# A change to a kernel

A Trainium2 kernel in Tile for eight cores. Each change is traced through the code before it is run; then its result is given, and at the end why.

## The inputs

From the reference program:

~~~python
D_MODEL = 1024
BATCH = 1
SEQ = 256
DEPTH = 2
N_A = DEPTH // 2
N_B = DEPTH - N_A
N_DENSE = (DEPTH + 1) // 2
N_MOE = DEPTH // 2
MEM_LEN = 256
HEAD_DIM = 64
MEM_HEADS = 4
MEM_DIM = MEM_HEADS * HEAD_DIM
MIX_DIM = D_MODEL - MEM_DIM
GLA_HEADS = 4
GLA_DV = MIX_DIM // GLA_HEADS
GLA_DK = GLA_DV // 2
GLA_KDIM = GLA_HEADS * GLA_DK
GLA_GATE_RANK = 16
GLA_GATE_NORM = 16.0
GLA_CHUNK = 64
DIFF_HEADS = MIX_DIM // (2 * HEAD_DIM)
DIFF_VDIM = 2 * HEAD_DIM
Q_BLOCK = 128
ROPE_THETA = 10000.0
FFN_DENSE = 2816
N_EXPERTS = 8
TOP_K = 2
FFN_EXPERT = 3584
MOE_BLOCK = 256
EPS = 1e-6
A_SPLITS = (GLA_KDIM, 2 * GLA_KDIM, 2 * GLA_KDIM + MIX_DIM, 2 * GLA_KDIM + 2 * MIX_DIM,
            2 * GLA_KDIM + 2 * MIX_DIM + GLA_GATE_RANK)
W_IN_A = 2 * GLA_KDIM + 2 * MIX_DIM + GLA_GATE_RANK + MEM_DIM
W_IN_B = MIX_DIM + MEM_DIM
kernel_name = "yoco_gla_diffattn_moe_memory"
_drawn_inputs = setup_float32
def setup_float32(seed: int = 0) -> dict:
    key = jax.random.key(0)
    ks = list(jax.random.split(key, 32))
    it = iter(ks)
    def normal(shape, scale):
        return jax.random.normal(next(it), shape, jnp.float32) * scale
    def w(shape, fan_in):
        return normal(shape, fan_in ** -0.5)
    def gain(shape):
        return 1.0 + normal(shape, 0.02)
    return {
        "x": normal((BATCH, SEQ, D_MODEL), 1.0),
        "mem": normal((BATCH, MEM_LEN, D_MODEL), 1.0),
        "g_mix": gain((DEPTH, D_MODEL)),
        "g_ffn": gain((DEPTH, D_MODEL)),
        "w_mem_kv": w((DEPTH, D_MODEL, 2 * MEM_DIM), D_MODEL),
        "w_out": w((DEPTH, D_MODEL, D_MODEL), D_MODEL),
        "w_in_a": w((N_A, D_MODEL, W_IN_A), D_MODEL),
        "w_gk_up": w((N_A, GLA_GATE_RANK, GLA_KDIM), GLA_GATE_RANK),
        "b_gk": normal((N_A, GLA_KDIM), 0.01),
        "g_gla": gain((N_A, GLA_DV)),
        "g_kv": gain((D_MODEL,)),
        "w_kv": w((D_MODEL, 2 * MIX_DIM), D_MODEL),
        "w_in_b": w((N_B, D_MODEL, W_IN_B), D_MODEL),
        "lambda_q1": normal((N_B, HEAD_DIM), 0.1),
        "lambda_k1": normal((N_B, HEAD_DIM), 0.1),
        "lambda_q2": normal((N_B, HEAD_DIM), 0.1),
        "lambda_k2": normal((N_B, HEAD_DIM), 0.1),
        "g_subln": gain((N_B, DIFF_VDIM)),
        "w_dense_gate": w((N_DENSE, D_MODEL, FFN_DENSE), D_MODEL),
        "w_dense_up": w((N_DENSE, D_MODEL, FFN_DENSE), D_MODEL),
        "w_dense_down": w((N_DENSE, FFN_DENSE, D_MODEL), FFN_DENSE),
        "w_router": w((N_MOE, D_MODEL, N_EXPERTS), D_MODEL),
        "w_exp_gate": w((N_MOE, N_EXPERTS, D_MODEL, FFN_EXPERT), D_MODEL),
        "w_exp_up": w((N_MOE, N_EXPERTS, D_MODEL, FFN_EXPERT), D_MODEL),
        "w_exp_down": w((N_MOE, N_EXPERTS, FFN_EXPERT, D_MODEL), FFN_EXPERT),
        "g_final": gain((D_MODEL,)),
    }
def setup_float32(seed=0):
    import zlib
    import numpy as np
    out = dict(_drawn_inputs(seed))
    spreads = {}
    factors = {'b_gk': 8.0, 'g_kv': 3.203, 'g_subln': 2.723, 'g_final': 2.809}
    for name, (base, spread) in spreads.items():
        noise = np.random.default_rng([zlib.crc32(name.encode()), seed]).standard_normal(out[name].shape)
        drawn = base * np.exp(spread * noise) if base else spread * noise
        out[name] = __import__('jax').numpy.asarray(drawn.astype(out[name].dtype))
    for name, factor in factors.items():
        out[name] = (out[name] * factor).astype(out[name].dtype)
    return out
def setup_inputs():
    return {k: jnp.asarray(v).astype(jnp.bfloat16) for k, v in setup_float32(0).items()}
~~~

## The kernel

This version passes the check below. Parts that the changes do not touch are left out, as marked.

~~~python
import contextlib
import math
import numpy as np
import ml_dtypes
import concourse.bass as bass
from concourse import mybir
ALL = ("core_a", "core_b", "hbm")
BF = mybir.dt.bfloat16
F32 = mybir.dt.float32
F16 = mybir.dt.float16
I32 = mybir.dt.int32
ACT = mybir.ActivationFunctionType
OP = mybir.AluOpType
AX = mybir.AxisListType
ENG = mybir.EngineType
EPS = 1e-6
GROUPS = [list(range(8))]
LAMBDA_INIT = 0.8 - 0.6 * math.exp(-0.3)
ROWS, PASSES = 88, 3
K0, KN = (0, 6), (6, 2)
KS = range(8)
def input_shard_spec():
    return {
        "w_exp_gate": (None, ALL, None, None),
        "w_exp_up": (None, ALL, None, None),
        "w_exp_down": (None, ALL, None, None),
        "w_dense_gate": (None, None, ALL),
        "w_dense_up": (None, None, ALL),
        "w_dense_down": (None, ALL, None),
        "w_out": (None, None, ALL),
        "w_in_b": (None, None, ALL),
        "w_router": (None, ALL, None),
        "w_mem_kv": (None, None, ALL),
    }
def _constants():
    f = np.zeros((8, 128, 16), np.float32)
    t = np.zeros((8, 128, 512), np.float16)
    b = np.zeros((8, 128, 64), np.float32)
    inv = (10000.0 ** (-np.arange(32, dtype=np.float32) / 32)).astype(np.float32)
    ang = np.arange(256, dtype=np.float32)[:, None] * inv[None, :]
    cos = np.cos(ang).T
    sin = np.sin(ang).T
    for c in range(8):
        diff = c < 6
        if diff:
            t[c, :, 0:256] = np.concatenate([cos, cos, cos, cos], 0)
            t[c, :, 256:512] = np.concatenate([-sin, sin, -sin, sin], 0)
        else:
            t[c, :, 0:256] = 1.0
        f[c, :, 0] = c % 2
        f[c, :, 1] = float(diff)
        f[c, :, 2] = float(not diff)
        f[c, :, 4 + c] = 1.0
        for i in range(32):
            tk = 32 * c + i
            b[c, tk % 128, 32 * (tk // 128) + i] = 1.0
    return f, t, b.astype(ml_dtypes.bfloat16)
def kernel(tc, ins, outs):
    nc = tc.nc
    V, S, P, T, Y = nc.vector, nc.scalar, nc.gpsimd, nc.tensor, nc.sync
    pid = nc.partition_id()
    head = pid // 2
    half = pid % 2
    cf_np, ct_np, cb_np = _constants()
    ct_d = nc.inline_tensor(ct_np, name="cst_f16")
    cf_d = nc.inline_tensor(cf_np, name="cst_f32")
    cb_d = nc.inline_tensor(cb_np, name="cst_bf16")
    keep = contextlib.ExitStack()
    keep.enter_context(tc.manual_schedule(engines={ENG.SP, ENG.Activation, ENG.DVE, ENG.PE, ENG.Pool}))
    pc = keep.enter_context(tc.sbuf_pool(name="pc", bufs=1))
    pe = keep.enter_context(tc.sbuf_pool(name="pe", bufs=1))
    ps = keep.enter_context(tc.psum_pool(name="ps", bufs=8))
    early = contextlib.ExitStack()
    pw = early.enter_context(tc.sbuf_pool(name="pw", bufs=1))
    pt = early.enter_context(tc.sbuf_pool(name="pt", bufs=10))
    def psum(shape, dt=F32):
        return ps.tile(shape, dt, name="ps", tag="ps")
    def mm(out, lhsT, rhs, start=True, stop=True):
        return T.matmul(out, lhsT, rhs, start=start, stop=stop)
    tags = {}
    for t, names in {
        "A": "xpo mixA yR mixB", "B": "mem x1A x2A", "C": "junk0 memT yS",
        "E": "w_qm w_q1", "F": "w_v0 w_k1", "G": "w_g0 w_v1", "D": "w_du wr", "H": "wo0 wo1", "I": "xrT x2T",
    }.items():
        for n_ in names.split():
            tags[n_] = t
    def wt(name, shape, dt=BF):
        return pw.tile(shape, dt, name=name, tag=tags.get(name, name))
    def tmp(name, shape, dt=F32):
        return pt.tile(shape, dt, name=name, tag="t")
    queue = []
    def ld(out, in_, depth=0):
        i = Y.dma_start(out=out, in_=in_)
        if depth is None:
            return
        if depth and len(queue) >= depth:
            tc.add_manual_dep(i.ins, queue[-depth], mybir.DependencyInfo(
                mybir.DependencyClass.Sync, mybir.DependencyReason.DATA))
        queue.append(i.ins.name)
    def preload(name):
        S.preload_act_table_set(name)
    preload("natural_log_exp_and_others")
    wm = pc.tile([128, 512], BF, name="wm")
    V.memset(wm[:], 1.0)
    w_dg = wt("w_dg", [128, 8, 352])
    w_du = wt("w_du", [128, 8, 352])
    w_dd = wt("w_dd", [128, 3, 1024])
    xin = ins["x"]
    xpo = wt("xpo", [128, 2, 1024])
    cb = pc.tile([128, 64], BF, name="cb")
    ident = pc.tile([128, 128], BF, name="ident")
    id16 = pc.tile([128, 128], F16, name="id16")
    identf = wt("identf", [128, 128], F32)
    triu = wt("triu", [128, 128])
    dmask = wt("dmask", [128, 128])
    selk = wt("selk", [128, 128])
    causal = wt("causal", [128, 2, 256])
    ones = wm[:, 0:128]
    P.affine_select(ident[:], ones, [[1, 128]], OP.is_equal, 0.0, base=0, channel_multiplier=-1)
    P.tensor_copy(id16[:], ident[:])
    P.affine_select(triu[:], ones, [[1, 128]], OP.is_ge, 0.0, base=0, channel_multiplier=-1)
    P.tensor_copy(dmask[:], triu[:])
    P.memset(dmask[0:64, 64:128], 0.0)
    P.tensor_copy(identf[:], ident[:])
    P.memset(selk[:], 0.0)
    P.tensor_copy(selk[64:128, 0:64], ident[64:128, 64:128])
    P.memset(causal[:], 0.0)
    P.affine_select(causal[:], causal[:], [[128, 2], [-1, 256]], OP.is_ge, -1e30, base=0, channel_multiplier=1)
    ident, triu, dmask = ident[:], triu[:], dmask[:]
    cbv = cb_d[bass.ds(pid, 1), :, :].rearrange("o p f -> (o p) f")
    cf = wt("cf", [128, 16], F32)
    ct = wt("ct", [128, 512], F16)
    gst = wt("gst", [16, 128])
    gst2 = wt("gst2", [32, 128])
    wa = ins["w_in_a"][0].rearrange("(k p) n -> p k n", p=128)
    w_gk = wt("w_gk", [128, 8, 16])
    w_qm = wt("w_qm", [128, 8, 64])
    w_k0 = wt("w_k0", [128, 8, 96])
    wgk = wt("wgk", [16, 96])
    bgk = wt("bgk", [1, 96])
    mem = wt("mem", [128, 2, 1024])
    wml = wt("wml", [128, 2, 8, 64])
    w_q0 = wt("w_q0", [128, 8, 96])
    w_v0 = wt("w_v0", [128, 8, 256])
    vrow = wt("vrow", [1, 576])
    vall = wt("vall", [128, 576])
    ggla, gsub = vall[:, 0:192], vall[:, 448:576]
    lqk = vall[:, 192:448].rearrange("p (i f) -> p i f", i=4)
    w_g0 = wt("w_g0", [128, 8, 256])
    wo0 = wt("wo0", [128, 4, 2, 128])
    wod = ins["w_out"]
# ... lines 152 to 164 left out
    tiny += [(vrow[:, 192 + 64 * i:256 + 64 * i], ins[n][:, :])
             for i, n in enumerate(["lambda_q1", "lambda_k1", "lambda_q2", "lambda_k2"])]
    tiny += [(vrow[:, 448:576], ins["g_subln"][:, :]), (gst2[0:16, :], ins["g_ffn"].rearrange("l (k p) -> (l k) p", p=128)),
             (gst2[16:24, :], ins["g_kv"].rearrange("(k p) -> k p", p=128)),
             (gst2[24:32, :], ins["g_final"].rearrange("(k p) -> k p", p=128))]
    def ld_tiny(n):
        for _ in range(n):
            ld(*tiny.pop(0), None)
# ... lines 173 to 189 left out
    for w_, d_ in ((w_dg, ins["w_dense_gate"]), (w_du, ins["w_dense_up"])):
        dv = d_[0].rearrange("(k p) n -> p k n", p=128)
        for k in range(0, 8, 2):
            ld(w_[:, k:k + 2, :], dv[:, k:k + 2, :], 6 if w_ is w_dg and k < 6 else 4)
            if smalls:
                ld(*smalls.pop(0), None)
    def load_l1():
        ld(w_q1[:], ins["w_in_b"][0].rearrange("(p k) n -> p k n", k=8), 4)
        wkv = ins["w_kv"].rearrange("(p k) n -> p k n", k=8)
# ... lines 199 to 213 left out
    weg_t = pe.tile([128, 7, 8, 512], BF, name="weg")
    weg = [weg_t[:, i] for i in range(7)]
    weu = [pe.tile([128, 8, 512], BF, name="weu%d" % i) for i in range(4)]
    def ld_gu(t, d, i):
        for k in KS:
            ld(t[:, k, :], d[:, k, 512 * i:512 * i + 512], 7)
    eps = pc.tile([128, 1], F32, name="eps")
    V.memset(eps[:], EPS)
    onesf = wt("onesf", [128, 128], F32)
    V.memset(onesf[:], 1.0)
    def warm(n):
        w_ps = psum([128, 512])
        for _ in range(n):
            mm(w_ps[:], wm[:, 0:128], wm[:])
    warm(7)
    gT = pc.tile([128, 48], F32, name="gT")
    def gains(src, a, b):
        g_ps = psum([128, b - a], BF)
        T.transpose(g_ps[:], src[:], ident[0:b - a, 0:b - a])
        V.tensor_copy(gT[:, a:b], g_ps[:])
    gains(gst, 0, 16)
    n_rs = [0]
    def rstd_of(out, ss, n, scale=None):
        n_rs[0] += 1
        t = pc.tile(list(out.shape), F32, name="rs_tmp%d" % n_rs[0])
        S.activation(t[:], ss, ACT.Ln, bias=eps[0:out.shape[0], :], scale=1.0 / n if scale is None else scale)
        S.activation(out, t[:], ACT.Exp, scale=-0.5)
    def bcast_rows(rs, name, m=128):
        dg = tmp(name + "d", [128, 2, 128], F16)
        for b in range(2):
            V.tensor_scalar(dg[:, b, :], id16[:], rs[:, b:b + 1], None, OP.mult)
        o_ps = psum([m, 256])
        mm(o_ps[:], wm[:, 0:m], dg[:].rearrange("p b f -> p (b f)"))
        o = tmp(name, [m, 256])
        S.copy(o[:], o_ps[:])
        return o
    iota_i = pc.tile([128, 96], I32, name="iota_i")
    P.iota(iota_i[:], [[1, 96]], base=1, channel_multiplier=0)
    iota = pc.tile([128, 96], F32, name="iota")
# ... lines 253 to 257 left out
    r0 = wt("r0", [128, 2], F32)
    S.activation(junk0[:], xpo[:, 1, :], ACT.Square, accum_out=ss0[:, 1:2])
    S.activation(junk0[:], xpo[:, 0, :], ACT.Square, accum_out=ss0[:, 0:1])
    rstd_of(r0[:], ss0[:], 1024)
    tps = {}
    for b in (1, 0):
        tp = tps[b] = psum([128, 8, 128], BF)
        for k in KS:
            T.transpose(tp[:, k, :], xpo[:, b, 128 * k:128 * k + 128], ident)
    def hg(b):
        for k0 in (0, 4):
            V.tensor_tensor(hgT[:, k0:k0 + 4, 128 * b:128 * b + 128], tps[b][:, k0:k0 + 4, :],
                            gT[:, k0:k0 + 4].unsqueeze(2).broadcast_to([128, 4, 128]), OP.mult)
    hg(1)
    hg(0)
# ... lines 273 to 277 left out
    for b in range(2):
        tp = psum([128, 8, 128], BF)
        for k in KS:
            T.transpose(tp[:, k, :], mem[:, b, :].rearrange("p (c k) -> p k c", k=8)[:, k, :], ident)
        mts.append(tp)
    rb0 = bcast_rows(r0, "rb0", 16)
    for b in range(2):
        S.copy(memT[:, :, 128 * b:128 * b + 128], mts[b][:])
    gl_ps = psum([16, 256])
    for k in KS:
# ... lines 288 to 293 left out
    z_ps = psum([96, 256])
    mm(z_ps[:], wgk[:], gl[:], True, False)
    mm(z_ps[:], bgk[:], wm[0:1, 0:256], False, True)
    kv_ps = psum([128, 256])
    for k in KS:
# ... lines 299 to 301 left out
    ze = tmp("ze", [96, 256])
    S.activation(ze[:], za[:], ACT.Exp, scale=-1.0)
    zl = tmp("zl", [96, 256])
    S.activation(zl[:], ze[:], ACT.Ln, bias=1.0)
    kvb = wt("kvb", [128, 256], F16)
    S.copy(kvb[:], kv_ps[:])
    qm = wt("qm", [64, 128], F16)
    S.copy(qm[:], qm_ps[:])
    kT_ps = psum([96, 256])
    for k in KS:
        mm(kT_ps[:], w_k0[:, k, :], hgT[:, k, :], k == 0, k == 7)
    qT_ps = psum([96, 128])
    for k in KS:
        mm(qT_ps[:], w_q0[:, k, :], hgT[:, k, 128:256], k == 0, k == 7)
    def collect(n, *tiles):
        return tc.collective(replica_groups=GROUPS, shared_outs=list(tiles), sems=n)
    def exchange(cc, sems, pairs):
        incs = []
        for sem, (kind, dst, src, pat) in zip(sems, pairs):
            incs.append(cc.remote_dma_broadcast_einops(dst, src, remote_sem=sem, **{kind: pat},
                                                       **({"sizes": {"k": 8}} if pat is REMAP else {})))
        for sem, inc, (kind, dst, src, pat) in zip(sems, incs, pairs):
            cc.wait_inc(sem, inc, acquire=[dst])
    GATHER = "R p f -> S p R f"
    REMAP = "R (a k) f -> S (R a) k f"
    QS = 96 ** -0.5
# ... lines 328 to 335 left out
    kvm = wt("kvm", [128, 8, 256], F16)
    with collect(1, kvm[:]) as cc:
        exchange(cc, cc.sems, [("repeat", kvm[:], kvb[:], GATHER)])
    gk = tmp("gk", [96, 256])
    V.scalar_tensor_tensor(gk[:], z_ps[:], 0.0, zl[:], OP.min, OP.subtract)
    B = tmp("B", [96, 256])
    for b in (1, 0):
        V.tensor_tensor_scan(B[:, 128 * b:128 * b + 128], onesf[0:96, :], gk[:, 128 * b:128 * b + 128], 0.0, OP.mult, OP.add)
    I16 = 1.0 / 16.0
    Bo = B[:, 128:256]
    Bc = tmp("Bc", [96, 128])
    V.tensor_tensor(Bc[:].rearrange("p (c t) -> p c t", c=2), Bo.rearrange("p (c t) -> p c t", c=2),
                    B[:, 159:224:64].unsqueeze(2).broadcast_to([96, 2, 64]), OP.subtract)
    pb = wt("pb", [96, 1], F32)
    V.tensor_scalar(pb[:], B[:, 127:128], I16, None, OP.mult)
# ... lines 351 to 453 left out
    with collect(3, mixA[:], x1A[:], ssA1[:]) as cc:
        exchange(cc, cc.sems[:1], [("repeat", mixA[:], mixT[:].rearrange("p b f -> p (b f)"), GATHER)])
# ... lines 456 to 477 left out
        x1p = x1_ps[:].rearrange("p a t -> p (a t)")
        def sumsq_part(x_ps, name):
            sq = wt("sq_" + name, [128, 256])
            S.activation(sq[:], x_ps, ACT.Square)
            s_ps = psum([128, 2])
            for b in range(2):
                mm(s_ps[:, b:b + 1], sq[:, 128 * b:128 * b + 128], ones[:, 0:1])
            s_ = wt("ssp_" + name, [128, 2], F32)
            S.copy(s_[:], s_ps[:])
            return s_
# ... lines 488 to 492 left out
        exchange(cc, cc.sems[1:], [("repeat", x1A[:], x1g[:], GATHER), ("repeat", ssA1[:], ssp1[:], GATHER)])
# ... lines 494 to 512 left out
    warm(12)
    def rstd_gathered(ssA, name):
        s_ = wt("ssum_" + name, [128, 2], F32)
        V.tensor_reduce(s_[:], ssA[:].rearrange("p r b -> p b r"), AX.X, OP.add)
        r_ = wt("rs_" + name, [128, 2], F32)
        rstd_of(r_[:], s_[:], 1024)
        return r_
    rs1 = rstd_gathered(ssA1, "x1")
    M = (128, 128, 96)
# ... lines 522 to 545 left out
    y_ps = [psum([128, 2, 256]) for j in range(4)]
# ... lines 547 to 551 left out
    for j in range(4):
        if j % 2:
            S.copy(yS[:, 2 * j:2 * j + 2, :], y_ps[j][:])
        else:
            V.tensor_copy(yS[:, 2 * j:2 * j + 2, :], y_ps[j][:])
    wr = wt("wr", [128, 2, 8, 128], F16)
    for i, src in enumerate((w_qh, w_kh)):
        s4 = src[:].rearrange("p k (a b c) -> p (k a) b c", a=2, b=2)
        d4 = wr[:, i].rearrange("p k (a b c) -> p (k a) b c", a=2, b=2)
        for bb in range(2):
            S.copy(d4[:, :, bb, :], s4[:, :, 1 - bb, :])
    yR = wt("yR", [128, 8, 256], F16)
    x2A = wt("x2A", [128, 8, 256], F16)
    ssA2 = wt("ssA2", [128, 8, 2], F32)
    with collect(3, yR[:], x2A[:], ssA2[:]) as cc:
        exchange(cc, cc.sems[:1], [("rearrange", yR[:], yS[:], "R p S f -> S p R f")])
        wo1 = wt("wo1", [128, 8, 128])
        ld(wo1[:], wod[1].rearrange("(p k) n -> p k n", k=8), 7)
# ... lines 570 to 574 left out
        for a in range(2):
            sel_m = selk[64:128, :] if a == 0 else ident[64:128, :]
            mm(KM_ps[:], sel_m, kv1[64:128, a, :], a == 0, a == 1)
        KM = wt("KM", [128, 256], F16)
        V.tensor_scalar(KM[:], KM_ps[:], ism, None, OP.mult)
        VM_ps = psum([128, 2, 2, 64], F16)
        for b in range(2):
            for a in range(2):
                T.transpose(VM_ps[:, b, a, :], kv1[64:128, 2 + a, 128 * b:128 * b + 128],
                            id16[64:128, 64:128])
        VM = wt("VM", [128, 2, 128], F16)
        V.tensor_scalar(VM[:], VM_ps[:].rearrange("p b a f -> p b (a f)"), ism, None, OP.mult)
# ... lines 587 to 592 left out
        V.tensor_tensor(nlam[:], lam[:, 1:2], lam[:, 0:1], OP.subtract)
        V.tensor_scalar(nlam[:], nlam[:], -LAMBDA_INIT, isd, OP.add, OP.mult)
        V.tensor_scalar(nlam[:], nlam[:], ism, None, OP.add)
        x2_ps = psum([128, 256])
        mm(x2_ps[:], identf[:], x1T[:], True, False)
        warm(6)
        for r in KS:
            mm(x2_ps[:], ident, yR[:, r, :], False, r == 7)
        x2b = wt("x2b", [128, 256], F16)
        V.tensor_copy(x2b[:], x2_ps[:])
        ssp2 = sumsq_part(x2_ps[:], "x2")
        x2T = wt("x2T", [128, 256], F32)
        V.tensor_copy(x2T[:], x2_ps[:])
        exchange(cc, cc.sems[1:], [("repeat", x2A[:], x2b[:], REMAP), ("repeat", ssA2[:], ssp2[:], GATHER)])
    warm(9)
    def proj(w, add=None):
        o = psum([128, 256])
        for k in KS:
            mm(o[:], w[:, k, :], x2A[:, k, :], k == 0, k == 7 and add is None)
        if add is not None:
            mm(o[:], id16[:], add[:], False, True)
        return o
    ka = proj(w_kh, KM)
    kr = psum([128, 256])
# ... lines 617 to 619 left out
    rsd = wt("rsd", [128, 2], F32)
    V.tensor_scalar(rsk[:], rs2[:], isd, ism, OP.mult, OP.add)
    for k in KS:
        mm(kr[:], wr[:, 1, k, :], x2A[:, k, :], k == 0, k == 7)
# ... lines 624 to 637 left out
    V.tensor_tensor(t2[0][:], kr[:], sr[:], OP.mult)
    V.tensor_tensor(K1[:], t1[0][:], t2[0][:], OP.add)
    V.tensor_tensor(t2[1][:], qr[:], ct[:, 256:512], OP.mult)
    V.tensor_tensor(Q1[:], t1[1][:], t2[1][:], OP.add)
    v_pss = []
    for b in range(2):
        v_ps = psum([128, 128])
        for k in KS:
            mm(v_ps[:], x2A[:, k, 128 * b:128 * b + 128], w_vh[:, k, :], k == 0, False)
        mm(v_ps[:], id16[:], VM[:, b, :], False, True)
        v_pss.append(v_ps)
    V1 = wt("V1", [128, 2, 4, 64], F16)
    for b in range(2):
        v2 = v_pss[b][:].rearrange("p (h f) -> p h f", h=2)
        S.activation(V1[:, b, 0:4:3, :], v2, ACT.Copy, scale=rsk[:, b:b + 1])
        S.activation(V1[:, b, 1, :], v2[:, 1, :], ACT.Copy, scale=rsd[:, b:b + 1])
        S.activation(V1[:, b, 2, :], v2[:, 0, :], ACT.Copy, scale=rsd[:, b:b + 1])
    mx1 = wt("mx1", [128, 4], F32)
    sm1 = wt("sm1", [128, 4], F32)
    smn = wt("smn", [128, 4], F32)
    sps, pTs, p1s = {}, {}, {}
    for qb in range(2):
        for a in range(2):
            s_ps = sps[2 * qb + a] = psum([128, 256])
            mm(s_ps[:], ident, causal[:, qb, :], True, False)
    for qb in range(2):
        for a in range(2):
            s_ps = sps[2 * qb + a]
            mm(s_ps[:], Q1[64 * a:64 * a + 64, 128 * qb:128 * qb + 128], K1[64 * a:64 * a + 64, :], False, True)
            V.reduce_max(mx1[:, 2 * qb + a:2 * qb + a + 1], s_ps[:], AX.X)
        m2 = mx1[:, 2 * qb:2 * qb + 2]
        V.tensor_scalar(m2, m2, sc2[:, qb:qb + 1], -1.0, OP.mult, OP.mult)
        for a in range(2):
            n = 2 * qb + a
            p1 = p1s[n] = wt("p%d" % n, [128, 256], F16)
            S.activation(p1[:], sps[n][:], ACT.Exp, bias=mx1[:, n:n + 1], scale=sc2[:, qb:qb + 1], accum_out=sm1[:, n:n + 1])
    warm(3)
    mixT1_ps = psum([128, 2, 128], F16)
    mixT1 = wt("mixT1", [128, 2, 128], F16)
    o1s, ods, fos = {}, {}, {}
    for qb in range(2):
        for a in range(2):
            n = 2 * qb + a
            pT_ps = psum([128, 2, 128], F16)
            for b in range(2):
                T.transpose(pT_ps[:, b, :], p1s[n][:, 128 * b:128 * b + 128], id16[:])
            pT = pTs[n] = wt("pT%d" % n, [128, 2, 128], F16)
            V.tensor_copy(pT[:], pT_ps[:])
        m2 = sm1[:, 2 * qb:2 * qb + 2]
        V.reciprocal(m2, m2)
        warm(1)
        V.tensor_tensor(smn[:, qb:qb + 1], sm1[:, 2 * qb + 1:2 * qb + 2], nlam[:], OP.mult)
    for qb in range(2):
# ... lines 691 to 695 left out
    for qb in range(2):
        n = 2 * qb
        ot = tmp("ot", [128, 128])
        S.activation(ot[:], o1s[n + 1][:], ACT.Copy, scale=smn[:, qb:qb + 1])
        od = ods[qb] = tmp("od", [128, 128])
        V.scalar_tensor_tensor(od[:], o1s[n][:], sm1[:, n:n + 1], ot[:], OP.mult, OP.add)
    warm(3)
    for qb in range(2):
        sso = wt("sso%d" % qb, [128, 1], F32)
        S.activation(junk[:, 0:128], ods[qb][:], ACT.Square, accum_out=sso[:])
        fo = fos[qb] = wt("fo%d" % qb, [128, 1], F32)
        S.activation(sso[:], sso[:], ACT.Ln, bias=eps[:], scale=1.0 / 128)
        S.activation(fo[:], sso[:], ACT.Exp, scale=nh[:])
        mo = wt("mo%d" % qb, [128, 128], F16)
        V.scalar_tensor_tensor(mo[:], ods[qb][:], fo[:], gv[:], OP.mult, OP.mult)
        T.transpose(mixT1_ps[:, qb, :], mo[:], id16[:])
    V.tensor_copy(mixT1[:], mixT1_ps[:])
    x3T_ps = psum([128, 256])
    mm(x3T_ps[:], identf[:], x2T[:], True, False)
    x3t_ps = [psum([128, 128]) for b in range(2)]
    for b in range(2):
        mm(x3t_ps[b][:], x2T[:, 128 * b:128 * b + 128], identf[:], True, False)
    warm(5)
    mixB = wt("mixB", [128, 8, 256], F16)
    x3A = pc.tile([128, 8, 256], F16, name="x3A")
    lgA = wt("lgA", [128, 8, 18], F32)
    with collect(3, mixB[:], lgA[:], x3A[:]) as cc:
        exchange(cc, cc.sems[:1], [("repeat", mixB[:], mixT1[:].rearrange("p b f -> p (b f)"), REMAP)])
        for k in KS:
            mm(x3T_ps[:], wo1[:, k, :], mixB[:, k, :], False, k == 7)
        x3T = wt("x3T", [128, 256], F32)
        V.tensor_copy(x3T[:], x3T_ps[:])
        lg = wt("lg", [128, 2, 9], F32)
        for b in range(2):
            for k in KS:
                mm(x3t_ps[b][:], mixB[:, k, 128 * b:128 * b + 128], wo1[:, k, :], False, k == 7)
            S.activation(junk[:, 0:128], x3t_ps[b][:], ACT.Square, accum_out=lg[:, b, 8:9])
        lp_ps = psum([128, 2, 8])
        for b in range(2):
# ... lines 735 to 737 left out
        for b in range(2):
            V.tensor_copy(x3b[:, 128 * b:128 * b + 128], x3t_ps[b][:])
        warm(11)
        exchange(cc, cc.sems[1:], [("repeat", lgA[:], lg[:].rearrange("p b f -> p (b f)"), GATHER), ("repeat", x3A[:], x3b[:], GATHER)])
    lt = wt("lt", [128, 2, 9], F32)
    V.tensor_reduce(lt[:], lgA[:].rearrange("p r (b f) -> p b f r", b=2), AX.X, OP.add)
    r3 = pc.tile([128, 2], F32, name="r3")
    rstd_of(r3[:].unsqueeze(2), lt[:, :, 8:9], 1024)
    gate = pc.tile([128, 2], F32, name="gate")
    sel = pc.tile([128, 2], BF, name="sel")
    selr = wt("selr", [128, 2], F32)
    t8 = pc.tile([128, 2, 8], F32, name="t8")
    le = pc.tile([128, 2], F32, name="le")
    ex = pc.tile([128, 4], F32, name="ex")
    nl1 = pc.tile([128, 2], F32, name="nl1")
# ... lines 753 to 757 left out
    V.tensor_copy(sel[:], selr[:])
    cnt_ps = psum([128, 1])
    pos_ps = psum([128, 2])
    mm(cnt_ps[:], ones, sel[:, 0:1], True, False)
    mm(cnt_ps[:], ones, sel[:, 1:2], False, True)
    mm(pos_ps[:, 0:1], triu, sel[:, 0:1])
    mm(pos_ps[:, 1:2], triu, sel[:, 1:2], True, False)
    mm(pos_ps[:, 1:2], ones, sel[:, 0:1], False, True)
    cnt_i = pc.tile([128, 1], I32, name="cnt_i")
    pass_f = pc.tile([128, 1], F32, name="pass_f")
    V.tensor_scalar(pass_f[:], cnt_ps[:], ROWS + 0.5, 1.0, OP.is_gt, OP.add)
    for i in range(2, PASSES):
        V.scalar_tensor_tensor(pass_f[:], cnt_ps[:], i * ROWS + 0.5, pass_f[:], OP.is_gt, OP.add)
    V.tensor_copy(cnt_i[:], pass_f[:])
    pos = pc.tile([128, 2], F32, name="pos")
    V.tensor_tensor(pos[:], pos_ps[:, 0:2], selr[:], OP.mult)
    Dr = pc.tile([128, 2, ROWS], F16, name="Dr")
    def rows():
        for b in range(2):
            V.tensor_scalar(Dr[:, b, :], iota[:, 0:ROWS], pos[:, b:b + 1], r3[:, b:b + 1], OP.is_equal, OP.mult)
    rows()
    exd = pc.tile([128, 2], F32, name="exd")
    Dg = pc.tile([128, 2, ROWS], BF, name="Dg")
    early.close()
    pd = keep.enter_context(tc.sbuf_pool(name="pd", bufs=1, reuse_waits="tile"))
    for i in (4, 5, 6):
        weu.append(pd.tile([128, 8, 512], BF, name="weu%d" % i))
        ld_gu(weu[i], eud, i)
    wed = [[pd.tile([128, 14, 128 * kn], BF, name="wed%d%d" % (n, q)) for q in range(2)] for n, kn in enumerate(KN)]
    for n, kn in enumerate(KN):
        for q in range(2):
            cuts = range(0, 15, 2) if n == 0 else (0, 7, 14) if q == 0 else (0, 6, 10, 14)
            for a, b in zip(cuts, cuts[1:]):
                ld(wed[n][q][:, a:b, :], edd[:, 14 * q + a:14 * q + b, 128 * K0[n]:128 * (K0[n] + kn)],
                   max(4, 6 - a // 2) if n == q == 0 else 4)
    xsT = pd.tile([128, 8, 96], BF, name="xsT")
    DgT = pd.tile([96, 256], BF, name="DgT")
    hE = pd.tile([128, 28, 96], BF, name="hE")
    sgE = [pd.tile([128, 384], F32, name="sgE%d" % i) for i in range(2)]
    ysb = pd.tile([96, 1024], BF, name="ysb")
    yT = pd.tile([128, 8, 96], BF, name="yT")
    oS = [pd.tile([128, 8, 32 * kn], BF, name="oS%d" % n) for n, kn in enumerate(KN)]
    w0 = weg[0].rearrange("p k f -> p (k f)")
    oR = [w0[:, 256 * K0[n]:256 * (K0[n] + kn)].rearrange("p (s f) -> p s f", s=8) for n, kn in enumerate(KN)]
    yA = weg_t[0:32, 1:3].rearrange("p i k f -> p (i k f)").rearrange("p (r f) -> p r f", r=8)
    for n in range(2):
        P.memset(oS[n][:], 0.0)
    x3v = x3A[:].rearrange("p r (b f) -> p r b f", b=2)
    selm = cb[:]
    warm(3)
    passes = nc.values_load(cnt_i[0:1, 0:1], min_val=1, max_val=PASSES)
    V.tensor_scalar(nl1[:], t8[:, :, 0], -1.0, None, OP.mult)
    V.tensor_tensor(nl1[:], nl1[:], r3[:], OP.mult)
    for b in range(2):
        S.activation(ex[:, b:b + 1], t8[:, b, 1:2], ACT.Exp, bias=nl1[:, b:b + 1], scale=r3[:, b:b + 1])
        S.activation(ex[:, 2 + b:3 + b], le[:, b:b + 1], ACT.Exp, bias=nl1[:, b:b + 1], scale=r3[:, b:b + 1])
    preload("silu_and_others")
    xr = pd.tile([128, 8, 32], F16, name="xr")
    def gates_T(w):
        dt_ps = psum([128, 2, 128], BF)
        for b in range(2):
            T.transpose(dt_ps[0:w, b, :], Dg[:, b, 0:w], ident)
        V.tensor_copy(DgT[0:w, :], dt_ps[0:w].rearrange("p b f -> p (b f)"))
    def residual():
        xr_ps = psum([128, 8, 32])
        for k in KS:
            for b in range(2):
                mm(xr_ps[:, k, :], x3v[:, k, b, :], selm[:, 32 * b:32 * b + 32], b == 0, b == 1)
        S.copy(xr[:], xr_ps[:])
    def gate_up(w, h):
        for i in (0, 4):
            xs_ps = psum([128, 4, w])
            for jj in range(4):
                for b in range(2):
                    mm(xs_ps[:, jj, :], x3v[:, i + jj, b, :], Dr[:, b, 0:w], b == 0, b == 1)
            V.tensor_tensor(xsT[:, i:i + 4, 0:w], xs_ps[:],
                            gT[:, 24 + i:28 + i].unsqueeze(2).broadcast_to([128, 4, w]), OP.mult)
        V.tensor_scalar(exd[:], ex[:, 0:2], 1.0, None, OP.add)
        V.reciprocal(exd[:], exd[:])
        V.tensor_tensor(gate[:], exd[:], ex[:, 2:4], OP.mult)
        for b in range(2):
            V.tensor_scalar(Dg[:, b, :], iota[:, 0:w], pos[:, b:b + 1], gate[:, b:b + 1], OP.is_equal, OP.mult)
        for i in range(7):
            G_ps = psum([128, 4, w])
            U_ps = psum([128, 4, w])
            for wgt, o in ((weg, G_ps), (weu, U_ps)):
                for c in range(4):
                    for k in KS:
                        mm(o[:, c, :], wgt[i][:, k, 128 * c:128 * c + 128], xsT[:, k, 0:w], k == 0, k == 7)
            if i == 1:
                gates_T(w)
            if i == 2:
                V.tensor_scalar(pos[:], pos[:], float(ROWS), None, OP.subtract)
                rows()
            gs = sgE[i % 2][:, 0:4 * w].rearrange("p (a f) -> p a f", a=4)
            S.activation(gs, G_ps[:], ACT.Silu)
            V.tensor_tensor(h[:, 4 * i:4 * i + 4, 0:w], gs, U_ps[:], OP.mult)
    def down(n, w, h, between=()):
        if n:
            y_ps = [psum([128, 128 * KN[1]])]
        else:
            y_ps = [psum([128, 3, w]) for _ in range(2)]
        for i in range(28):
            for at, f in between:
                if i == at:
                    f()
            if n:
                mm(y_ps[0][0:w, :], h[:, i, 0:w], wed[1][i // 14][:, i % 14, :], i == 0, i == 27)
            else:
                for k in range(6):
                    mm(y_ps[k // 3][:, k % 3, :], wed[0][i // 14][:, i % 14, 128 * k:128 * k + 128], h[:, i, 0:w],
                       i == 0 and k % 3 == 0, i == 27 and k % 3 == 2)
        if n:
            V.tensor_copy(ysb[0:w, 768:1024], y_ps[0][0:w, :])
        else:
            S.copy(yT[:, 0:3, 0:w], y_ps[0][:])
            V.tensor_copy(yT[:, 3:6, 0:w], y_ps[1][:])
    def rows_first(w):
        y_ps = [psum([128, 3, 128], BF) for _ in range(2)]
        for k in range(6):
            T.transpose(y_ps[k // 3][0:w, k % 3, :], yT[:, k, 0:w], ident)
        for e, q in ((S.copy, 0), (V.tensor_copy, 1)):
            e(ysb[0:w, 384 * q:384 * q + 384], y_ps[q][0:w].rearrange("p k f -> p (k f)"))
    def combine(n, w):
        kn = KN[n]
        ov = oS[n][:].rearrange("p s (k t) -> p k s t", k=kn)
        for k in range(0, kn, 2):
            c_ps = psum([128, 2, 256])
            for kk in range(2):
                c = 128 * (K0[n] + k + kk)
                mm(c_ps[:, kk, :], ysb[0:w, c:c + 128], DgT[0:w, :])
            V.tensor_tensor(ov[:, k:k + 2], c_ps[:].rearrange("p k (s t) -> p k s t", s=8), ov[:, k:k + 2], OP.add)
    residual()
    w = ROWS
    loop = tc.For_i(0, passes, iteration_sync="reg_based", keep_semaphores=True)
    with loop:
        gate_up(w, hE)
        down(0, w, hE)
        down(1, w, hE, ((4, lambda: rows_first(w)), (9, lambda: combine(0, w))))
        combine(1, w)
    preload("natural_log_exp_and_others")
    cc = keep.enter_context(collect(3, oR[0], oR[1], yA))
    inc = []
    for n in range(2):
        inc.append(cc.remote_dma_broadcast_einops(oR[n], oS[n][:], remote_sem=cc.sems[n], rearrange="R p S f -> S p R f"))
    for n in range(2):
        cc.wait_inc(cc.sems[n], inc[n], acquire=[oR[n]])
    sqf = pd.tile([128, 8, 32], BF, name="sqf")
    yf = pd.tile([128, 8, 32], F16, name="yf")
    sf_ps = psum([32, 1])
    yt_ps = [psum([32, kn, 128], F16) for kn in KN]
    for n, kn in enumerate(KN):
        m = slice(K0[n], K0[n] + kn)
        xf_ps = psum([128, kn, 32])
        o = xf_ps[:].rearrange("p k t -> p (k t)")
        mm(o, id16[:], xr[:, m, :].rearrange("p k t -> p (k t)"), True, False)
        for r in KS:
            mm(o, ident, oR[n][:, r, :], False, r == 7)
        S.activation(sqf[:, m], xf_ps[:], ACT.Square)
        for k in range(kn):
            mm(sf_ps[:], sqf[:, K0[n] + k, :], ones[:, 0:1], n == 0 and k == 0, n == 1 and k == kn - 1)
        V.tensor_tensor(yf[:, m], xf_ps[:], gT[:, 40 + K0[n]:40 + K0[n] + kn].unsqueeze(2).broadcast_to([128, kn, 32]), OP.mult)
        for k in range(kn):
            T.transpose(yt_ps[n][:, k, :], yf[:, K0[n] + k, :], id16[:])
    rf = pd.tile([32, 1], F32, name="rf")
    rstd_of(rf[:], sf_ps[:], 1024)
    yt = pd.tile([32, 1024], BF, name="yt")
    V.tensor_scalar(yt[:, 0:768], yt_ps[0][:].rearrange("p k f -> p (k f)"), rf[:], None, OP.mult)
    S.activation(yt[:, 768:1024], yt_ps[1][:].rearrange("p k f -> p (k f)"), ACT.Copy, scale=rf[:])
    exchange(cc, cc.sems[2:], [("repeat", yA, yt[:], GATHER)])
    Y.dma_start(out=outs[0][0].rearrange("(r p) d -> p r d", r=8), in_=yA)
    tc.clear_semaphores(loop.semaphores)
    keep.close()
~~~

## The check

Each version is built for the chip and then run in the instruction-level simulator with its race detector on. The run must end, and the outputs must be finite and agree with the reference within bounds. A version can fail by a data race, a semaphore race, a deadlock, NaN or inf, wrong values, a read of memory that it has not written, or a refusal by the build. The simulator fills memory that was never written with NaN and refuses most reads of bytes that still belong to an earlier tile. Tile gives a tile its slot at its first write; tiles of one tag take their slots in the order in which the code first writes them, while other ready work may be reordered; a deadlock over slots is found when the kernel is built.

## Change 1, to the kernel above

~~~diff
--- before.py
+++ after.py
@@ -17,7 +17,7 @@
 GROUPS = [list(range(8))]
 LAMBDA_INIT = 0.8 - 0.6 * math.exp(-0.3)
 ROWS, PASSES = 88, 3
-K0, KN = (0, 6), (6, 2)
+K0, KN = (0, 7), (7, 1)
 KS = range(8)
 def input_shard_spec():
     return {
@@ -69,12 +69,12 @@
     keep.enter_context(tc.manual_schedule(engines={ENG.SP, ENG.Activation, ENG.DVE, ENG.PE, ENG.Pool}))
     pc = keep.enter_context(tc.sbuf_pool(name="pc", bufs=1))
     pe = keep.enter_context(tc.sbuf_pool(name="pe", bufs=1))
-    ps = keep.enter_context(tc.psum_pool(name="ps", bufs=8))
     early = contextlib.ExitStack()
+    pools = [early.enter_context(tc.psum_pool(name="ps", bufs=8))]
     pw = early.enter_context(tc.sbuf_pool(name="pw", bufs=1))
     pt = early.enter_context(tc.sbuf_pool(name="pt", bufs=10))
     def psum(shape, dt=F32):
-        return ps.tile(shape, dt, name="ps", tag="ps")
+        return pools[0].tile(shape, dt, name="ps", tag="ps")
     def mm(out, lhsT, rhs, start=True, stop=True):
         return T.matmul(out, lhsT, rhs, start=start, stop=stop)
     tags = {}
@@ -110,6 +110,7 @@
     cb = pc.tile([128, 64], BF, name="cb")
     ident = pc.tile([128, 128], BF, name="ident")
     id16 = pc.tile([128, 128], F16, name="id16")
+    zero = pc.tile([128, 512], BF, name="zero")
     identf = wt("identf", [128, 128], F32)
     triu = wt("triu", [128, 128])
     dmask = wt("dmask", [128, 128])
@@ -124,6 +125,7 @@
     P.tensor_copy(identf[:], ident[:])
     P.memset(selk[:], 0.0)
     P.tensor_copy(selk[64:128, 0:64], ident[64:128, 64:128])
+    P.memset(zero[:], 0.0)
     P.memset(causal[:], 0.0)
     P.affine_select(causal[:], causal[:], [[128, 2], [-1, 256]], OP.is_ge, -1e30, base=0, channel_multiplier=1)
     ident, triu, dmask = ident[:], triu[:], dmask[:]
@@ -779,6 +781,8 @@
     exd = pc.tile([128, 2], F32, name="exd")
     Dg = pc.tile([128, 2, ROWS], BF, name="Dg")
     early.close()
+    pools[0] = keep.enter_context(tc.psum_pool(name="ps2", bufs=4, reuse_waits="tile"))
+    pcm = keep.enter_context(tc.psum_pool(name="pcm", bufs=1, reuse_waits="tile"))
     pd = keep.enter_context(tc.sbuf_pool(name="pd", bufs=1, reuse_waits="tile"))
     for i in (4, 5, 6):
         weu.append(pd.tile([128, 8, 512], BF, name="weu%d" % i))
@@ -795,16 +799,15 @@
     hE = pd.tile([128, 28, 96], BF, name="hE")
     sgE = [pd.tile([128, 384], F32, name="sgE%d" % i) for i in range(2)]
     ysb = pd.tile([96, 1024], BF, name="ysb")
-    yT = pd.tile([128, 8, 96], BF, name="yT")
+    yT = pd.tile([128, 7, 96], BF, name="yT")
     oS = [pd.tile([128, 8, 32 * kn], BF, name="oS%d" % n) for n, kn in enumerate(KN)]
     w0 = weg[0].rearrange("p k f -> p (k f)")
     oR = [w0[:, 256 * K0[n]:256 * (K0[n] + kn)].rearrange("p (s f) -> p s f", s=8) for n, kn in enumerate(KN)]
-    yA = weg_t[0:32, 1:3].rearrange("p i k f -> p (i k f)").rearrange("p (r f) -> p r f", r=8)
-    for n in range(2):
-        P.memset(oS[n][:], 0.0)
     x3v = x3A[:].rearrange("p r (b f) -> p r b f", b=2)
     selm = cb[:]
-    warm(3)
+    comb = [pcm.tile([128, 2, 256], F32, name="comb%d" % i) for i in range(4)]
+    for c in comb:
+        mm(c[:].rearrange("p k t -> p (k t)"), ident, zero[:], True, False)
     passes = nc.values_load(cnt_i[0:1, 0:1], min_val=1, max_val=PASSES)
     V.tensor_scalar(nl1[:], t8[:, :, 0], -1.0, None, OP.mult)
     V.tensor_tensor(nl1[:], nl1[:], r3[:], OP.mult)
@@ -856,7 +859,7 @@
         if n:
             y_ps = [psum([128, 128 * KN[1]])]
         else:
-            y_ps = [psum([128, 3, w]) for _ in range(2)]
+            y_ps = [psum([128, m, w]) for m in (4, 3)]
         for i in range(28):
             for at, f in between:
                 if i == at:
@@ -864,67 +867,80 @@
             if n:
                 mm(y_ps[0][0:w, :], h[:, i, 0:w], wed[1][i // 14][:, i % 14, :], i == 0, i == 27)
             else:
-                for k in range(6):
-                    mm(y_ps[k // 3][:, k % 3, :], wed[0][i // 14][:, i % 14, 128 * k:128 * k + 128], h[:, i, 0:w],
-                       i == 0 and k % 3 == 0, i == 27 and k % 3 == 2)
+                for k in range(7):
+                    mm(y_ps[k // 4][:, k % 4, :], wed[0][i // 14][:, i % 14, 128 * k:128 * k + 128], h[:, i, 0:w],
+                       i == 0 and k % 4 == 0, i == 27 and k in (3, 6))
         if n:
-            V.tensor_copy(ysb[0:w, 768:1024], y_ps[0][0:w, :])
+            V.tensor_copy(ysb[0:w, 896:1024], y_ps[0][0:w, :])
         else:
-            S.copy(yT[:, 0:3, 0:w], y_ps[0][:])
-            V.tensor_copy(yT[:, 3:6, 0:w], y_ps[1][:])
+            S.copy(yT[:, 0:4, 0:w], y_ps[0][:])
+            V.tensor_copy(yT[:, 4:7, 0:w], y_ps[1][:])
     def rows_first(w):
-        y_ps = [psum([128, 3, 128], BF) for _ in range(2)]
-        for k in range(6):
-            T.transpose(y_ps[k // 3][0:w, k % 3, :], yT[:, k, 0:w], ident)
-        for e, q in ((S.copy, 0), (V.tensor_copy, 1)):
-            e(ysb[0:w, 384 * q:384 * q + 384], y_ps[q][0:w].rearrange("p k f -> p (k f)"))
+        for e, a, b in ((S.copy, 0, 4), (V.tensor_copy, 4, 7)):
+            y_ps = psum([128, b - a, 128], BF)
+            for k in range(a, b):
+                T.transpose(y_ps[0:w, k - a, :], yT[:, k, 0:w], ident)
+            e(ysb[0:w, 128 * a:128 * b], y_ps[0:w].rearrange("p k f -> p (k f)"))
     def combine(n, w):
-        kn = KN[n]
-        ov = oS[n][:].rearrange("p s (k t) -> p k s t", k=kn)
-        for k in range(0, kn, 2):
-            c_ps = psum([128, 2, 256])
-            for kk in range(2):
-                c = 128 * (K0[n] + k + kk)
-                mm(c_ps[:, kk, :], ysb[0:w, c:c + 128], DgT[0:w, :])
-            V.tensor_tensor(ov[:, k:k + 2], c_ps[:].rearrange("p k (s t) -> p k s t", s=8), ov[:, k:k + 2], OP.add)
+        for k in range(K0[n], K0[n] + KN[n]):
+            mm(comb[k // 2][:, k % 2, :], ysb[0:w, 128 * k:128 * k + 128], DgT[0:w, :], False, k % 2 == 1)
+    def sums(n):
+        ov = oS[n][:].rearrange("p s (k t) -> p k s t", k=KN[n])
+        for j, k in enumerate(range(0, KN[n], 2)):
+            c, m = K0[n] + k, min(2, KN[n] - k)
+            (S.copy if j % 2 == 0 and n == 0 else V.tensor_copy)(
+                ov[:, k:k + m], comb[c // 2][:, c % 2:c % 2 + m, :].rearrange("p k (s t) -> p k s t", s=8))
     residual()
     w = ROWS
     loop = tc.For_i(0, passes, iteration_sync="reg_based", keep_semaphores=True)
     with loop:
         gate_up(w, hE)
         down(0, w, hE)
-        down(1, w, hE, ((4, lambda: rows_first(w)), (9, lambda: combine(0, w))))
+        down(1, w, hE, ((8, lambda: rows_first(w)), (16, lambda: combine(0, w))))
         combine(1, w)
     preload("natural_log_exp_and_others")
-    cc = keep.enter_context(collect(3, oR[0], oR[1], yA))
+    yA = [pd.tile([128, 2, 64 * kn + n], F32, name="yA%d" % n) for n, kn in enumerate(KN)]
+    cc = keep.enter_context(collect(4, oR[0], oR[1], yA[0][:], yA[1][:]))
     inc = []
     for n in range(2):
+        sums(n)
         inc.append(cc.remote_dma_broadcast_einops(oR[n], oS[n][:], remote_sem=cc.sems[n], rearrange="R p S f -> S p R f"))
     for n in range(2):
         cc.wait_inc(cc.sems[n], inc[n], acquire=[oR[n]])
     sqf = pd.tile([128, 8, 32], BF, name="sqf")
     yf = pd.tile([128, 8, 32], F16, name="yf")
+    yt = [pd.tile([32, 64 * kn + n], F32, name="yt%d" % n) for n, kn in enumerate(KN)]
     sf_ps = psum([32, 1])
-    yt_ps = [psum([32, kn, 128], F16) for kn in KN]
     for n, kn in enumerate(KN):
         m = slice(K0[n], K0[n] + kn)
-        xf_ps = psum([128, kn, 32])
-        o = xf_ps[:].rearrange("p k t -> p (k t)")
-        mm(o, id16[:], xr[:, m, :].rearrange("p k t -> p (k t)"), True, False)
+        xf_ps = comb[n][:].rearrange("p k t -> p (k t)")[:, 0:32 * kn]
+        xf = xf_ps.rearrange("p (k t) -> p k t", t=32)
+        mm(xf_ps, id16[:], xr[:, m, :].rearrange("p k t -> p (k t)"), True, False)
         for r in KS:
-            mm(o, ident, oR[n][:, r, :], False, r == 7)
-        S.activation(sqf[:, m], xf_ps[:], ACT.Square)
+            mm(xf_ps, ident, oR[n][:, r, :], False, r == 7)
+        S.activation(sqf[:, m], xf, ACT.Square)
+        V.tensor_tensor(yf[:, m], xf, gT[:, 40 + K0[n]:40 + K0[n] + kn].unsqueeze(2).broadcast_to([128, kn, 32]), OP.mult)
         for k in range(kn):
             mm(sf_ps[:], sqf[:, K0[n] + k, :], ones[:, 0:1], n == 0 and k == 0, n == 1 and k == kn - 1)
-        V.tensor_tensor(yf[:, m], xf_ps[:], gT[:, 40 + K0[n]:40 + K0[n] + kn].unsqueeze(2).broadcast_to([128, kn, 32]), OP.mult)
+        yt_ps = psum([32, kn, 128], F16)
         for k in range(kn):
-            T.transpose(yt_ps[n][:, k, :], yf[:, K0[n] + k, :], id16[:])
-    rf = pd.tile([32, 1], F32, name="rf")
-    rstd_of(rf[:], sf_ps[:], 1024)
-    yt = pd.tile([32, 1024], BF, name="yt")
-    V.tensor_scalar(yt[:, 0:768], yt_ps[0][:].rearrange("p k f -> p (k f)"), rf[:], None, OP.mult)
-    S.activation(yt[:, 768:1024], yt_ps[1][:].rearrange("p k f -> p (k f)"), ACT.Copy, scale=rf[:])
-    exchange(cc, cc.sems[2:], [("repeat", yA, yt[:], GATHER)])
-    Y.dma_start(out=outs[0][0].rearrange("(r p) d -> p r d", r=8), in_=yA)
+            T.transpose(yt_ps[:, k, :], yf[:, K0[n] + k, :], id16[:])
+        if n:
+            V.tensor_copy(yt[n][:, 0:64].bitcast(F16), yt_ps[:, 0, :])
+            rstd_of(yt[n][:, 64:65], sf_ps[:], 1024)
+        else:
+            S.copy(yt[n][:].bitcast(F16), yt_ps[:].rearrange("p k f -> p (k f)"))
+    inc = []
+    for n in range(2):
+        inc.append(cc.remote_dma_broadcast_einops(yA[n][:], yt[n][:], remote_sem=cc.sems[2 + n],
+                                                  repeat="R (a k) f -> S (R a) k f", sizes={"k": 2}))
+    for n in range(2):
+        cc.wait_inc(cc.sems[2 + n], inc[n], acquire=[yA[n][:]])
+    yo = pd.tile([128, 2, 1024], BF, name="yo")
+    for k in range(2):
+        rf = yA[1][:, k, 64:65]
+        V.tensor_scalar(yo[:, k, 0:896], yA[0][:, k, :].bitcast(F16), rf, None, OP.mult)
+        S.activation(yo[:, k, 896:1024], yA[1][:, k, 0:64].bitcast(F16), ACT.Copy, scale=rf)
+        Y.dma_start(out=outs[0][0].rearrange("(p k) d -> p k d", k=2)[:, k, :], in_=yo[:, k, :])
     tc.clear_semaphores(loop.semaphores)
     keep.close()
~~~

### Trace

1. The diff, in order.
 - `K0, KN = (0, 7), (7, 1)`: seven column blocks in the first part, one in the second. It resizes `wed`, `oS`, `oR`.
 - The PSUM pool `ps` (8 slots) moves under `early`; `psum()` draws from `pools[0]`.
 - New `zero` [128,512] BF in `pc`, memset on Pool.
 - After `early.close()`: `ps2` (4 slots) and `pcm` (1 slot per tag).
 - `yT` shrinks to 7 blocks; the old `yA` view, the `oS` memsets and `warm(3)` go.
 - Four `comb` banks, each started by a zero matmul.
 - `down` and `rows_first` re-split 4+3; `combine` accumulates into `comb`; new `sums`.
 - Hooks move to trips 8 and 16.
 - Tail: four semaphores, new `yA`, `yt`, `yo`, rstd sent with the rows, two output DMAs.

2. PSUM count and lifetimes. `comb` is [128,2,256] F32, 2048 bytes, one bank each: 4 banks. `ps2` has 4 slots of one bank. Total 8. Is any old `ps` tile used after `early.close()`? `cnt_ps` is read into `pass_f`, and `pos_ps` into `pos`, both above the close. `x3t_ps` and `lp_ps` belong to the previous collective. No printed later line names an early PSUM tile. Both new pools carry `reuse_waits="tile"`, as `pd` does.

3. Slots in the loop. `gate_up`: `xs_ps` two in turn, then `G_ps`, `U_ps` per i, plus `dt_ps` at i=1; each is evacuated in the same trip. `down(0)`: two tiles. `down(1)`: one long-lived tile, first written at i=0; at i=8 `rows_first` writes two tiles, each copied out at once. That makes three in flight of four. The long-lived tile is copied after i=27, with no tile needed in between. `combine` takes no slot. No cycle over slots appears.

4. Sizes and flags in `down(0)`. `[128, 4, 88]` F32 is 1408 bytes, under 2048. At i=0, k=0 and k=4 carry start; k=1 to 3 and 5, 6 carry none. The Trainium skill's PSUM page says a first_mm clears the bits of the whole bank over the quadrants written, so k=1 finds clear bits and overwrites its own columns. At i=27 stop falls on k=3 and k=6. `wed[0][q]` is [128,14,896], and slice `128*k` at k=6 ends at 896. For n=1, `wed[1][q]` is [128,14,128], filled from 896:1024 by cuts 0,7,14 and 0,6,10,14; output `[0:88, 128]`. Indices agree.

5. `rows_first` and `ysb`. Part (0,4): four transposes into [88,4,128] BF, copied to columns 0:512. Part (4,7): three, to 512:896. `down(1)` writes 896:1024. All 1024 columns are written before `combine` reads them: `combine(0)` at i=16 reads 0:896, `combine(1)` reads 896:1024 after the copy.

6. Does `comb` accumulate correctly over runtime trips? The start: `mm(c..., ident, zero[:], True, False)` covers 512 columns and 128 partitions, so it overwrites with zero and sets all bits. `zero` is filled by `P.memset(zero[:], 0.0)`, in `pc`, which outlives `early`. In trip 1, k=0 writes comb[0][:,0], k=1 comb[0][:,1], k=6 comb[3][:,0], and k=7 comb[3][:,1], all with start False, so all add. On the chip a last trip (3) adds again; stop has no effect on the bits by the same page. Does anything start in these banks in between? Other starts land in `ps2` banks only. On the chip the sum is therefore the total over passes. Rows beyond 88 of `DgT` are not read.

7. `sums` against the removed memsets. n=0: k=0,2,4 with m=2 from comb[0..2], k=6 with c=6, m=1 from comb[3][:,0:1]. n=1: k=0, c=7, m=1 from comb[3][:,1:2]. `ov` covers 7 and 1 blocks, so every byte of `oS` is written before its send. Blocks alternate ACT and DVE on different banks: comb[0] ACT, comb[1] DVE, comb[2] ACT, comb[3] DVE twice.

8. Reuse of `comb[0]` and `comb[1]` for `xf_ps`. The start matmul on comb[0] columns 0:224 needs the ACT copy of comb[0] finished; it is an access to the same tile, which Tile orders, and the received `oR` waits on a send that follows those copies. comb[1], columns 0:32, likewise after the DVE copy. Eight `oR` matmuls then add on the started columns. `sqf` (ACT) and `yf` (DVE) both read comb[n]: one bank, two engines. The PSUM page names that a collision if concurrent; the dependency tracker of Tile serialises same-bank pairs of two engines within a tensor. Closed there; the same form stood before over `xf_ps`.

9. `oR` views: `w0[:, 0:1792]` as 8×224, `w0[:, 1792:2048]` as 8×32, matching `oS` [128,8,224] and [128,8,32]. They sit in `weg[0]`, last read in the loop; `collect` names both as shared outs, so the remote writers are gated by it.

10. Tail data. `yt[0]` is [32,448] F32, viewed as 896 F16: seven blocks of 128. `yt[1]` is [32,65]: 64 words of F16 block 7, word 64 the rstd in true F32 from `rstd_of` ([32,1], `eps[0:32]`). All words are written. Pattern "R (a k) f -> S (R a) k f", k=2: source 32 rows, a=16, destination partition 16R+a, 8×16=128. Token 32R+2a+k equals 2p+k, which is what `"(p k) d -> p k d"` addresses. `rf` is [128,1] F32 at the same start partition as the data. PSUM holds F16 only as transpose output, which is read, not written, by ACT and DVE.

11. Semaphores: `collect(4, ...)` gives sems 0,1 for `oR`, 2,3 for `yA`; each gets one send and one wait. The output DMAs read `yo`, row sets disjoint. PSUM at the tail: `sf_ps` and two `yt_ps`, three of four slots, first written in code order.

12. SBUF space, in bytes per partition. `pe`: 57344+32768=90112. `pd`: weu 24576, wed 57344, xsT 1536, DgT 512, hE 5376, sgE 3072, ysb 2048, yT 1344, oS 4096, xr, sqf, yf 1536, yA 3584+544, yt 1792+288, yo 4096: 111744. `pc` printed: wm 1024, cb 128, ident and id16 512, zero 1024, eps 32, gT 192, iotas 768, x3A 4096, Dr and Dg 704, t8 64, ten small tiles 320, about seven rs_tmp 224: 9088. Sum 210944 against about 208 KiB: it fits by about 1,900 bytes. Left-out lines might hold another small `pc` tile; none is visible. In the early phase only `zero` adds 1024, and the `pw` total cannot be formed from the printed lines.

13. Weighing. No fault followed from the printed code. The thinnest point is space, with about 1,900 bytes to spare. The riskiest access is accumulation in `comb` across trips, closed on the chip by the `zero` matmul with start True and by no other start in those banks until `sums` has read them. The forecast is a pass.

Verdict before the run: it passes the check (chance of passing: 77 in 100).

### Result

The version passed the check.

## Why change 1 passed

A near version produced NaN or inf:

~~~text
concourse.bass_interp.WorkerFailure: Worker process crashed during simulation: 3 (exit code 1), 8 (exit code 1)
Worker 3 raised bass_rust.NonfiniteError: yt1_2104 has 1 nan elements, 0.02403846153846154%
(The other workers' errors are in this exception's `raised`, and on stderr.)
~~~

From that version to this one:

~~~diff
--- before.py
+++ after.py
@@ -900,5 +900,5 @@
         combine(1, w)
     preload("natural_log_exp_and_others")
-    yA = [pd.tile([128, 2, 128 * kn + 2 * n], F16, name="yA%d" % n) for n, kn in enumerate(KN)]
+    yA = [pd.tile([128, 2, 64 * kn + n], F32, name="yA%d" % n) for n, kn in enumerate(KN)]
     cc = keep.enter_context(collect(4, oR[0], oR[1], yA[0][:], yA[1][:]))
     inc = []
@@ -910,5 +910,5 @@
     sqf = pd.tile([128, 8, 32], BF, name="sqf")
     yf = pd.tile([128, 8, 32], F16, name="yf")
-    yt = [pd.tile([32, 128 * kn + 2 * n], F16, name="yt%d" % n) for n, kn in enumerate(KN)]
+    yt = [pd.tile([32, 64 * kn + n], F32, name="yt%d" % n) for n, kn in enumerate(KN)]
     sf_ps = psum([32, 1])
     for n, kn in enumerate(KN):
@@ -927,8 +927,8 @@
             T.transpose(yt_ps[:, k, :], yf[:, K0[n] + k, :], id16[:])
         if n:
-            V.tensor_copy(yt[n][:, 0:128], yt_ps[:, 0, :])
-            rstd_of(yt[n][:, 128:130].bitcast(F32), sf_ps[:], 1024)
+            V.tensor_copy(yt[n][:, 0:64].bitcast(F16), yt_ps[:, 0, :])
+            rstd_of(yt[n][:, 64:65], sf_ps[:], 1024)
         else:
-            S.copy(yt[n][:], yt_ps[:].rearrange("p k f -> p (k f)"))
+            S.copy(yt[n][:].bitcast(F16), yt_ps[:].rearrange("p k f -> p (k f)"))
     inc = []
     for n in range(2):
@@ -939,7 +939,7 @@
     yo = pd.tile([128, 2, 1024], BF, name="yo")
     for k in range(2):
-        rf = yA[1][:, k, 128:130].bitcast(F32)
-        V.tensor_scalar(yo[:, k, 0:896], yA[0][:, k, :], rf, None, OP.mult)
-        S.activation(yo[:, k, 896:1024], yA[1][:, k, 0:128], ACT.Copy, scale=rf)
+        rf = yA[1][:, k, 64:65]
+        V.tensor_scalar(yo[:, k, 0:896], yA[0][:, k, :].bitcast(F16), rf, None, OP.mult)
+        S.activation(yo[:, k, 896:1024], yA[1][:, k, 0:64].bitcast(F16), ACT.Copy, scale=rf)
         Y.dma_start(out=outs[0][0].rearrange("(p k) d -> p k d", k=2)[:, k, :], in_=yo[:, k, :])
     tc.clear_semaphores(loop.semaphores)
~~~

The risky spot is the row tile that carries two formats at once: F16 data and an fp32 rstd. The simulator tests the source of such a send for finiteness, in the dtype of the view through which it is read; the send reads `yt[n][:]` with no bitcast, so there it is the tile's declared dtype.

The near version declares `yt` as F16 `[32, 130]` for n = 1, which is 4160 elements, and 1/4160 is the printed 0.0240%. There `rstd_of(yt[n][:, 128:130].bitcast(F32), ...)` stores fp32 words as two F16 elements each. The upper half is harmless for any value below 2^121. The lower half is free mantissa bits, and five ones at its F16 exponent make it inf or NaN. That half is the likely element; the message names only the tile.

In the passing version `yt` and `yA` are F32, and `rstd_of(yt[n][:, 64:65], ...)` writes a true F32 element. The F16 data goes through `.bitcast(F16)`. A packed word is nonfinite in F32 only if eight exponent bits are ones, and these include the upper F16's whole exponent, so finite F16 data never forms one. The bytes sent have the same layout in both versions, so on a chip the near version should give the same result (not run).

The trace in hindsight. Step 6 decided most of the forecast: the `zero` matmul opens each `comb` bank and no other start falls there before `sums`. Step 10 described the F32 packing but did not ask whether packed words stay finite in the dtype in which the send reads them, which is the point that broke the near version. Step 12 recounts to 90112 + 111744 + 9088 = 210944. Its "about seven rs_tmp" is a guess: the printed calls account for `r0`, `rs1`, `r3` and the tail one, the rest would lie in left-out lines. The pass settles that the build finds space.

To carry over. When a change packs two dtypes into one tile through `bitcast`, check every element that is read as a number in the dtype of the view that reads it: fp32 bits read through an F16 view can be NaN, while finite F16 pairs read through an F32 view cannot.
